# Attention inner loop rewritten to compute key-major scores, with the softmax shift folded into the contraction and a finer-grained filler

A Trainium2 kernel in Tile, reviewed for correctness before it was run.

## The reference

~~~python
import jax, jax.numpy as jnp
from jax import lax
import numpy as np
D_MODEL = 1024
BATCH = 1
SEQ = 1024
DEPTH = 2
N_HEADS = D_MODEL // 128
QK_NOPE_DIM = 64
QK_ROPE_DIM = 32
QK_HEAD_DIM = QK_NOPE_DIM + QK_ROPE_DIM
V_HEAD_DIM = 64
ATTN_WIDTH = N_HEADS * V_HEAD_DIM
Q_LORA_RANK = D_MODEL // 4
KV_LORA_RANK = D_MODEL // 4
ROPE_THETA = 10000.0
Q_BLOCK = 128
FOURIER_WIDTH = D_MODEL // 2
FOURIER_GROUP_DIM = 128
N_FOURIER_GROUPS = FOURIER_WIDTH // FOURIER_GROUP_DIM
N_BRANCHES = 2
NORM_EPS = 1e-6
IN_WIDTH = (Q_LORA_RANK + KV_LORA_RANK + QK_ROPE_DIM + ATTN_WIDTH
            + 2 * FOURIER_WIDTH + N_BRANCHES * D_MODEL)
kernel_name = "hybrid_mla_fourier_gated_encoder"
def _rms_norm(x, g):
    xf = x.astype(jnp.float32)
    y = xf * lax.rsqrt(jnp.mean(xf * xf, axis=-1, keepdims=True) + NORM_EPS)
    return (y * g.astype(jnp.float32)).astype(x.dtype)
def _rope_tables(seq_len, dtype):
    half = QK_ROPE_DIM // 2
    inv_freq = ROPE_THETA ** (-jnp.arange(half, dtype=jnp.float32) / half)
    pos = jnp.arange(seq_len, dtype=jnp.float32)
    ang = pos[:, None] * inv_freq[None, :]
    return jnp.cos(ang).astype(dtype), jnp.sin(ang).astype(dtype)
def _apply_rope(x, cos, sin):
    half = QK_ROPE_DIM // 2
    x1, x2 = x[..., :half], x[..., half:]
    c, s = cos[:, None, :], sin[:, None, :]
    return jnp.concatenate([x1 * c - x2 * s, x2 * c + x1 * s], axis=-1)
def _split_in(p):
    sizes = [Q_LORA_RANK, KV_LORA_RANK, QK_ROPE_DIM, ATTN_WIDTH,
             FOURIER_WIDTH, FOURIER_WIDTH, D_MODEL]
    idx = []
    acc = 0
    for s in sizes:
        acc += s
        idx.append(acc)
    return jnp.split(p, idx, axis=-1)
def _bidirectional_attention(q, k, v):
    b, h, s, dk = q.shape
    nb = s // Q_BLOCK
    scale = QK_HEAD_DIM ** -0.5
    qb = q.reshape(b, h, nb, Q_BLOCK, dk).transpose(2, 0, 1, 3, 4)
    def one_block(q_blk):
        sc = jnp.einsum('bhqd,bhkd->bhqk', q_blk, k).astype(jnp.float32) * scale
        p = jax.nn.softmax(sc, axis=-1)
        return jnp.einsum('bhqk,bhkd->bhqd', p.astype(v.dtype), v)
    o = lax.map(one_block, qb)
    return o.transpose(1, 2, 0, 3, 4).reshape(b, h, s, V_HEAD_DIM)
def _mla_branch(c_q, c_kv, k_pe, q_latent_g, kv_latent_g, w_uq, w_ukv,
                q_head_g, k_head_g, cos, sin):
    b, s, _ = c_q.shape
    q = (_rms_norm(c_q, q_latent_g) @ w_uq).reshape(b, s, N_HEADS, QK_HEAD_DIM)
    kv = (_rms_norm(c_kv, kv_latent_g) @ w_ukv).reshape(b, s, N_HEADS, QK_NOPE_DIM + V_HEAD_DIM)
    k_nope, v = kv[..., :QK_NOPE_DIM], kv[..., QK_NOPE_DIM:]
    k_pe_h = jnp.broadcast_to(k_pe[:, :, None, :], (b, s, N_HEADS, QK_ROPE_DIM))
    k = jnp.concatenate([k_nope, k_pe_h], axis=-1)
    q = _rms_norm(q, q_head_g)
    k = _rms_norm(k, k_head_g)
    q = jnp.concatenate([q[..., :QK_NOPE_DIM], _apply_rope(q[..., QK_NOPE_DIM:], cos, sin)], axis=-1)
    k = jnp.concatenate([k[..., :QK_NOPE_DIM], _apply_rope(k[..., QK_NOPE_DIM:], cos, sin)], axis=-1)
    o = _bidirectional_attention(q.transpose(0, 2, 1, 3), k.transpose(0, 2, 1, 3),
                                 v.transpose(0, 2, 1, 3))
    return o.transpose(0, 2, 1, 3).reshape(b, s, ATTN_WIDTH)
def _fourier_branch(u):
    b, s, _ = u.shape
    ug = u.astype(jnp.float32).reshape(b, s, N_FOURIER_GROUPS, FOURIER_GROUP_DIM)
    f = jnp.real(jnp.fft.fft2(ug, axes=(1, 3), norm='ortho'))
    return f.reshape(b, s, FOURIER_WIDTH).astype(u.dtype)
def setup_inputs(seed: int = 0) -> dict:
    key = jax.random.key(seed)
    ks = jax.random.split(key, 14)
    L, D = DEPTH, D_MODEL
    def nrm(k, shape, fan_in):
        return jax.random.normal(k, shape, jnp.float32) * fan_in ** -0.5
    def gain(k, shape):
        return 1.0 + 0.05 * jax.random.normal(k, shape, jnp.float32)
    return {
        "x": jax.random.normal(ks[0], (BATCH, SEQ, D), jnp.float32),
        "norm_g": gain(ks[1], (L, D)),
        "w_in": nrm(ks[2], (L, D, IN_WIDTH), D),
        "q_latent_g": gain(ks[3], (L, Q_LORA_RANK)),
        "kv_latent_g": gain(ks[4], (L, KV_LORA_RANK)),
        "w_uq": nrm(ks[5], (L, Q_LORA_RANK, N_HEADS * QK_HEAD_DIM), Q_LORA_RANK),
        "w_ukv": nrm(ks[6], (L, KV_LORA_RANK, N_HEADS * (QK_NOPE_DIM + V_HEAD_DIM)), KV_LORA_RANK),
        "q_head_g": gain(ks[7], (L, QK_HEAD_DIM)),
        "k_head_g": gain(ks[8], (L, QK_HEAD_DIM)),
        "w_attn_proj": nrm(ks[9], (L, ATTN_WIDTH, D), ATTN_WIDTH),
        "w_fourier_proj": nrm(ks[10], (L, FOURIER_WIDTH, D), FOURIER_WIDTH),
        "b_merge": 0.1 * jax.random.normal(ks[11], (L, N_BRANCHES, D), jnp.float32),
        "w_out": nrm(ks[12], (L, D, D), D) * (2 * DEPTH) ** -0.5,
    }
def reference(x, norm_g, w_in, q_latent_g, kv_latent_g, w_uq, w_ukv, q_head_g,
              k_head_g, w_attn_proj, w_fourier_proj, b_merge, w_out):
    _, s, _ = x.shape
    cos, sin = _rope_tables(s, x.dtype)
    for l in range(DEPTH):
        h = _rms_norm(x, norm_g[l])
        p = h @ w_in[l]
        c_q, c_kv, k_pe, z_a, u_f, z_f, g_a, g_f = _split_in(p)
        o_a = _mla_branch(c_q, c_kv, k_pe, q_latent_g[l], kv_latent_g[l], w_uq[l], w_ukv[l],
                          q_head_g[l], k_head_g[l], cos, sin)
        y_a = (o_a * jax.nn.silu(z_a)) @ w_attn_proj[l]
        y_f = (_fourier_branch(u_f) * jax.nn.silu(z_f)) @ w_fourier_proj[l]
        m = (jax.nn.sigmoid(g_a + b_merge[l, 0]) * y_a
             + jax.nn.sigmoid(g_f + b_merge[l, 1]) * y_f)
        x = x + m @ w_out[l]
    return x
_drawn_inputs = setup_inputs
def setup_inputs(seed=0):
    import zlib
    import numpy as np
    out = dict(_drawn_inputs(seed))
    spreads = {}
    factors = {'norm_g': 4.523,
     'q_latent_g': 8.0,
     'kv_latent_g': 8.0,
     'w_uq': 3.629,
     'w_ukv': 3.277,
     'q_head_g': 8.0,
     'k_head_g': 8.0,
     'w_attn_proj': 3.274,
     'b_merge': 8.0}
    for name, (base, spread) in spreads.items():
        noise = np.random.default_rng([zlib.crc32(name.encode()), seed]).standard_normal(out[name].shape)
        drawn = base * np.exp(spread * noise) if base else spread * noise
        out[name] = __import__('jax').numpy.asarray(drawn.astype(out[name].dtype))
    for name, factor in factors.items():
        out[name] = (out[name] * factor).astype(out[name].dtype)
    return out
~~~

## The kernel before

This version passed the check below.

Parts that the change does not touch are left out, as marked.

~~~python
from contextlib import ExitStack
import numpy as np
import concourse.bacc as bacc
import concourse.bass as bass
import concourse.tile as tile
from concourse import mybir
from concourse.bass_utils import run_bass_kernel_spmd
from concourse.masks import make_identity
F32 = mybir.dt.float32
F32R = mybir.dt.float32r
AF = mybir.ActivationFunctionType
ALU = mybir.AluOpType
AX = mybir.AxisListType
L, D, S, P = 2, 1024, 1024, 128
H, NOPE, ROPE, DK, DV = 8, 64, 32, 96, 64
KD = D // P
ST = S // P
NG = 4
EPS = 1e-6
CW = 544
KV = 2 * DV + ROPE
POOL_K = (0, 2, 4)
D1, D2 = 2, 4
B_ST = 3
F_PRE = (1, 2)
F_C = (0, 1, 0, 1, 0, 0, 0, 1)
F_LAT = (2, 2)
F_Q = (0, 1, 0, 1, 0, 1, 1, 0)
F_KV = (0, 0, 0, 2, 0, 3, 0, 0)
F_ATT = (0, 0, 0, 0, 2, 0, 0, 0, 0, 0, 0, 0, 0, 0, 0, 1, 0, 1, 0, 0, 0, 1, 0, 0, 0, 1, 0, 0, 0, 1, 0, 0, 0, 1, 0, 0, 0, 0, 0, 0, 0, 1, 0, 0, 0, 1, 0, 0, 0, 1, 0, 0, 0, 0, 0, 0, 0, 1, 0, 0, 0, 0, 0, 1)
B_P, B_PT, B_KT, B_PF, B_S = 6, 4, 2, 2, 3
ORD = "FVSV"
SEQ = ('u z0 T F0 z1 C0 G0 F1 z2 C1 F2 G1 C2 F3 z3 M C3 G2 G3', 'u z0 T F0 z1 C0 G0 F1 z2 C1 F2 G1 C2 F3 z3 G2 M C3 G3')
U0, ZF0, GA0, GF0 = 4, 8, 12, 20
def f(ap):
    return ap.bitcast(F32)
class Trunk:
    def __init__(self, ctx, tc, io):
        self.tc, self.nc, self.io = tc, tc.nc, io
        nc = self.nc
        self.ps_ctx = None
        pool = lambda name, bufs, **k: ctx.enter_context(tc.tile_pool(name=name, bufs=bufs, **k))
        self.const = pool("const", 1, side="left")
        self.wp = pool("wp", 2, side="left")
        self.io_p = pool("stage", B_ST, side="left")
        self.psum("p0")
        self.dram = pool("spill", 1, space=bass.MemoryType.DRAM)
        d = lambda name, shape: self.dram.tile(shape, F32, name=name)
        self.x1_d = d("x1_d", [KD, P, S])
        self.mf_d = d("mf_d", [KD, P, S])
        self.ga_d = d("ga_d", [KD, P, S])
        self.za_d = d("za_d", [H // 2, P, S])
        self.og_d = d("og_d", [H // 2, P, S])
        self.q_d = d("q_d", [P, ST, H, DK])
        self.kv_d = d("kv_d", [P, ST, H, KV])
        self.filler = None
        self.first = {}
        c = self.const
        self.ident = c.tile([P, P], F32, name="ident")
        make_identity(nc, self.ident)
        self.ones = c.tile([P, 1], F32, name="ones")
        nc.vector.memset(self.ones, 1.0)
        warm = c.tile([P, 1], F32, name="warm")
        nc.scalar.activation(warm, self.ones, AF.Square)
        self.mhalf = c.tile([P, 64], F32, name="mhalf")
        nc.gpsimd.memset(self.mhalf, -0.5)
        self.ng = c.tile([P, L, KD], F32, name="ng")
        nc.sync.dma_start(self.ng, io["norm_g"].rearrange("l p k -> p l k"))
        self.rt = c.tile([P, 4, ST, ROPE], F32, name="rt")
        self.rb = c.tile([P, S], F32, name="rb")
        self.r = c.tile([P, ST], F32, name="r")
    def constants(self):
        nc, io, c = self.nc, self.io, self.const
        self.qlg = c.tile([P, L, 2], F32, name="qlg")
        nc.sync.dma_start(self.qlg, io["q_latent_g"].rearrange("l p k -> p l k"))
        self.kvlg = c.tile([P, L, 2], F32, name="kvlg")
        nc.sync.dma_start(self.kvlg, io["kv_latent_g"].rearrange("l p k -> p l k"))
        self.bm = c.tile([P, L, 2, KD], F32, name="bm")
        nc.sync.dma_start(self.bm, io["b_merge"].rearrange("l p b k -> p l b k"))
        self.hg = c.tile([P, L, 2], F32, name="hg")
# ... lines 81 to 83 left out
        self.rg = c.tile([P, L, 2, ROPE], F32, name="rg")
# ... lines 85 to 87 left out
        self.cs = c.tile([P, 2, ST, 16], F32, name="cs")
        nc.sync.dma_start(self.cs, io["rope"].rearrange("j p t d -> p j t d"))
    def psum(self, name, tr=1, fl=3):
# ... lines 91 to 94 left out
        self.ps = self.ps_ctx.enter_context(self.tc.tile_pool(name=name, bufs=2, space=bass.MemoryType.PSUM))
    def mm_ps(self, name):
        return self.ps.tile([P, 1024], F32, tag="mm", name=name)
    def tr_ps(self, name):
        return self.ps.tile([P, 512], F32, tag="tr", bufs=self.tr_n, name=name)
    def pv_ps(self, name):
        if not self.attn:
            return self.fl_ps(name)
        return self.ps.tile([P, 512], F32, tag="pv", bufs=1, name=name)
    def fl_ps(self, name):
        return self.ps.tile([P, 512], F32, tag="fl", bufs=self.fl_n, name=name)
    def stage(self, src, name):
        t = self.io_p.tile([P, S], F32, tag="st", name=name)
        if src is not None:
            self.nc.sync.dma_start(t, src)
        return t
    def split_pool(self, src, hi, lo):
        nc = self.nc
        nc.gpsimd.tensor_scalar(hi, src, 1.0, 1.0, op0=ALU.mult, op1=ALU.mult)
        nc.gpsimd.tensor_tensor(lo, src, f(hi), op=ALU.subtract)
    def split_fast(self, src, hi, lo):
        nc = self.nc
        nc.scalar.activation(hi, src, AF.Copy)
        nc.vector.tensor_tensor(lo, src, f(hi), op=ALU.subtract)
    def wtile(self, src, K, name, rows=None):
        nc = self.nc
        raw = self.wp.tile([P, 1024], F32, tag="raw", name=f"{name}_r")
        hi = self.wp.tile([P, 1024], F32R, tag="hi", name=f"{name}_h")
        lo = self.wp.tile([P, 1024], F32R, tag="lo", name=f"{name}_l")
        n = K * P
        nc.sync.dma_start(raw[:, :n], src)
        self.split_pool(raw[:, :n], hi[:, :n], lo[:, :n])
        v = lambda t: t[:, :n].rearrange("p (k m) -> p k m", k=rows or K)
        return v(hi), v(lo)
    def wmat(self, pool, src, shape, step, name):
        nc = self.nc
        hi = pool.tile(shape, F32R, name=f"{name}_h")
        lo = pool.tile(shape, F32R, name=f"{name}_l")
        for k in range(0, shape[1], step):
            raw = self.wp.tile([P, 1024], F32, tag="raw", name=f"{name}_r{k}")
            r = raw[:, :step * shape[2]].rearrange("p (k m) -> p k m", k=step)
            nc.sync.dma_start(r, src[:, k:k + step, :])
            nc.scalar.activation(hi[:, k:k + step, :], r, AF.Copy)
            nc.vector.tensor_tensor(lo[:, k:k + step, :], r, f(hi[:, k:k + step, :]), op=ALU.subtract)
        return hi, lo
    def mm3(self, out, pairs):
        n = len(pairs)
        for i, (ah, al, bh, bl) in enumerate(pairs):
            self.nc.tensor.matmul(out, ah, bh, start=(i == 0), stop=False)
            self.nc.tensor.matmul(out, ah, bl, start=False, stop=False)
            self.nc.tensor.matmul(out, al, bh, start=False, stop=(i == n - 1))
    def fmc(self, ps, w, rhs, K, c):
        (wh, wl), (rh, rl) = w, rhs
        cs = slice(c * 512, c * 512 + 512)
        self.mm3(ps, [(wh[:, k, :], wl[:, k, :], rh[:, k, cs], rl[:, k, cs]) for k in range(K)])
    def fm(self, w, rhs, K, name):
        ps = self.mm_ps(name)
        for c in range(2):
            self.fmc(ps[:, c * 512:c * 512 + 512], w, rhs, K, c)
        return ps
    def evac(self, ps, hi, lo, scale=None):
        nc = self.nc
        if scale is None:
            nc.scalar.activation(hi, ps, AF.Copy)
            nc.vector.tensor_tensor(lo, ps, f(hi), op=ALU.subtract)
        else:
            nc.scalar.activation(hi, ps, AF.Copy, scale=scale)
            nc.vector.scalar_tensor_tensor(lo, ps, scale, f(hi), op0=ALU.mult, op1=ALU.subtract)
    def rstd(self, out, ss, n):
        nc = self.nc
        nc.vector.tensor_scalar(ss, ss, 1.0 / n, EPS, op0=ALU.mult, op1=ALU.add)
        w = 1
        for d in out.shape[1:]:
            w *= d
        nc.gpsimd.tensor_tensor(out, ss, self.mhalf[:, :w], op=ALU.pow)
    def fill(self, n=1):
        for _ in range(n):
            if self.filler is not None:
                next(self.filler, None)
    def feed(self, l, t, xt, pool, xg):
        nc = self.nc
        g = self.ng[:, l, t:t + 1]
        nc.scalar.activation(xg[0][:, t, :], xt, AF.Copy, scale=g)
        nc.vector.scalar_tensor_tensor(xg[1][:, t, :], xt, g, f(xg[0][:, t, :]), op0=ALU.mult, op1=ALU.subtract)
        if t == 0:
            self.acc = pool.tile([P, S], F32, tag="acc", bufs=1, name="acc")
            nc.scalar.activation(self.acc, xt, AF.Square)
        else:
            sq = pool.tile([P, S], F32, tag="sq", bufs=1, name=f"sq{t}")
            nc.scalar.activation(sq, xt, AF.Square)
            nc.vector.tensor_tensor(self.acc, self.acc, sq, op=ALU.add)
    def norm(self, pool):
        nc = self.nc
        ss_ps = self.pv_ps("ss_ps")
        for t in range(ST):
            nc.tensor.matmul(ss_ps[:, t:t + 1], self.acc[:, t * P:(t + 1) * P], self.ones, start=True, stop=True)
        ss = pool.tile([P, ST], F32, tag="ss", bufs=1, name="ss")
        nc.vector.tensor_copy(ss, ss_ps[:, :ST])
# ... lines 193 to 201 left out
    def tables(self, pool):
        nc = self.nc
        w = {"chan": 256, "pe": 516, "po": 512, "qo": 512, "qe": 512}
        t = pool.tile([P, 2, sum(w.values())], F32R, name="tables")
        nc.gpsimd.dma_start(t, self.io["tables"])
        alt = pool.tile([1, 1, 258], F32R, name="t_alt")
# ... lines 208 to 212 left out
        return out
    def u_products(self, l, i, xg, feed=None):
        nc = self.nc
        if i == 0:
# ... lines 217 to 241 left out
    def folded_u(self, l, xg, fp, fold):
        nc = self.nc
        mult, add, sub = ALU.mult, ALU.add, ALU.subtract
        for i in range(2):
# ... lines 246 to 248 left out
            t = lambda j, n: fp.tile([P, 512], F32, tag=f"h{j}", name=f"{n}{i}")
            r = [self.r[:, 2 * j + i:2 * j + i + 1] for j in range(4)]
            V = nc.vector
# ... lines 252 to 258 left out
            y = fp.tile([P, 4, 512], F32, tag="fy", name=f"fy{i}")
# ... lines 260 to 277 left out
    def fourier(self, g, fold, T, pool, mid):
        nc = self.nc
        add, sub = ALU.add, ALU.subtract
        V = nc.vector
        fh, fl = [self.part(fold, g, j) for j in range(2)]
        def pos(out, kind, tab, extra=False):
            tb = tab.rearrange("p j (k n) -> p j k n", k=2)
            if extra:
# ... lines 286 to 292 left out
        A = [pool.tile([P, 2, 2, P], F32R, tag=f"h{j}", name=f"A{j}_{g}") for j in range(2)]
        B = [pool.tile([P, 2, 2, P], F32R, tag=f"h{j + 2}", name=f"B{j}_{g}") for j in range(2)]
# ... lines 295 to 308 left out
    def channels(self, g, AB, T, pool, mid):
        nc = self.nc
        add, sub = ALU.add, ALU.subtract
        V = nc.vector
        A, B = AB
# ... lines 314 to 320 left out
        qs = pool.tile([P, 512], F32, tag="qs", name=f"qs{g}")
# ... lines 322 to 324 left out
        F = pool.tile([P, S], F32, tag="F", bufs=2, name=f"F{g}")
# ... lines 326 to 328 left out
    def gate(self, g, F, z, mid, gF):
        nc = self.nc
        V = nc.vector
# ... lines 332 to 336 left out
    def middle(self, m_ps, pool, mid, gF):
        nc = self.nc
        V = nc.vector
        G = pool.tile([P, NG, 2], F32, tag="G", name="G")
# ... lines 341 to 347 left out
    def phase_a(self, l, xg, fp, gF):
        nc, io = self.nc, self.io
        mult = ALU.mult
        T = None
        fold = [self.slot(f"fold{g}") for g in range(NG)]
        mid = [fp.tile([P, NG], F32R, name=f"mid{j}") for j in range(2)]
        mid += [fp.tile([P, NG], F32, name="mid2"), fp.tile([P, NG, 2], F32, name="mid3")]
        def make_z(g):
            ps = self.fm(self.wtile(io["w_fm"][l, ZF0 + g], KD, f"wz{g}"), xg, KD, f"zf{g}")
            z = fp.tile([P, S], F32, tag="z", bufs=2, name=f"zs{g}")
# ... lines 358 to 364 left out
        for step in SEQ[l].split():
            kind, g = step[0], int(step[1:] or 0)
            if kind == "u":
                self.folded_u(l, xg, fp, fold)
            elif kind == "z":
                zs[g] = make_z(g)
            elif kind == "T":
                T = self.tables(fp)
            elif kind == "F":
                ABs[g] = self.fourier(g, fold, T, fp, mid)
            elif kind == "M":
                m_ps = self.fl_ps("m_ps")[:, 0:NG]
                ch = T["chan"]
                self.mm3(m_ps, [(ch[:, 0, 0:P], ch[:, 1, 0:P], mid[0], mid[1])])
            elif kind == "C":
                Fs[g] = self.channels(g, ABs.pop(g), T, fp, mid)
            elif kind == "f":
                self.fill(g)
            elif kind == "G":
                self.gate(g, Fs.pop(g), zs.pop(g), mid, gF)
        self.middle(m_ps, fp, mid, gF)
    def fill_f(self, l, xg, gF):
        nc, io = self.nc, self.io
        for t in range(KD):
            w = self.wtile(io["w_fm"][l, GF0 + t], KD, f"wgf{t}")
            s = self.stage(None, f"sgf{t}")
            for c in range(2):
                cs = slice(c * 512, c * 512 + 512)
                ps = self.fl_ps(f"gf{t}{c}")
                self.fmc(ps, w, xg, KD, c)
                nc.vector.tensor_tensor(s[:, cs], ps, self.rb[:, cs], op=ALU.mult)
                yield
            nc.scalar.activation(s, s, AF.Sigmoid, bias=self.bm[:, l, 1, t:t + 1])
            w = self.wtile(io["w_fp"][l, t], NG, f"wyf{t}")
            for c in range(2):
                cs = slice(c * 512, c * 512 + 512)
                ps = self.fl_ps(f"yf{t}{c}")
                self.mm3(ps, [(w[0][:, k, :], w[1][:, k, :], gF[k][:, 0, cs], gF[k][:, 1, cs]) for k in range(NG)])
                nc.vector.tensor_tensor(s[:, cs], ps, s[:, cs], op=ALU.mult)
            nc.sync.dma_start(self.mf_d[t], s)
            yield
    def fill_a(self, l, xg):
        nc, io = self.nc, self.io
        for i, t, dst in [("a", t, self.za_d) for t in range(4)] + [("g", t, self.ga_d) for t in range(KD)]:
            w = self.wtile(io["w_fm"][l, t if i == "a" else GA0 + t], KD, f"w{i}a{t}")
            s = self.stage(None, f"s{i}a{t}")
            for c in range(2):
                cs = slice(c * 512, c * 512 + 512)
                ps = self.fl_ps(f"{i}a{t}{c}")
                self.fmc(ps, w, xg, KD, c)
                nc.vector.tensor_tensor(s[:, cs], ps, self.rb[:, cs], op=ALU.mult)
                if c == 1:
                    if i == "a":
                        e = self.stage(None, f"e{t}")
                        nc.scalar.activation(e, s, AF.Sigmoid)
                        nc.gpsimd.tensor_tensor(s, s, e, op=ALU.mult)
                    nc.sync.dma_start(dst[t], s)
                yield
    def load_c(self, l, half):
        a, n = ((0, 256), (256, 288))[half]
        ctx = ExitStack()
        pool = ctx.enter_context(self.tc.tile_pool(name=f"wc{l}{half}", bufs=1, side=self.os))
        self.w_c = self.wmat(pool, self.io["w_c"][l][:, :, a:a + n], [P, KD, n], 2, f"wc{half}")
        return ctx
    def latent(self, l, half, xg, w_pool, lat, cp, cb):
        tc, nc, io = self.tc, self.nc, self.io
        n = (256, 288)[half]
        ss = cp.tile([P, ST], F32, name=f"ssc{half}")
        rr = cp.tile([P, ST], F32, name=f"rrc{half}")
        wh, wl = self.w_c
        for t in range(ST):
            ts = slice(t * P, (t + 1) * P)
            ps = self.mm_ps(f"c{half}{t}")[:, :n]
            for k in range(KD):
                nc.tensor.matmul(ps, xg[0][:, k, ts], wh[:, k, :], start=(k == 0), stop=False)
                nc.tensor.matmul(ps, xg[0][:, k, ts], wl[:, k, :], start=False, stop=False)
                nc.tensor.matmul(ps, xg[1][:, k, ts], wh[:, k, :], start=False, stop=(k == KD - 1))
            nc.vector.tensor_scalar_mul(cb[:, t, :n], ps, self.r[:, t:t + 1])
            sq = cp.tile([P, 256], F32, tag="sqc", bufs=2, name=f"sqc{half}{t}")
            nc.scalar.activation(sq, cb[:, t, :256], AF.Square, accum_out=ss[:, t:t + 1])
            self.fill(F_C[t])
        w_pool.close()
        self.rstd(rr, ss, 256)
        for t in range(ST):
            nc.vector.tensor_scalar_mul(cb[:, t, 0:256], cb[:, t, 0:256], rr[:, t:t + 1])
        self.fill(F_LAT[0])
        g = (self.qlg, self.kvlg)[half]
        for k in range(2):
            for c in range(2):
                tp = self.tr_ps(f"lt{half}{k}{c}")
                for j in range(4):
                    nc.tensor.transpose(tp[:, j * P:(j + 1) * P], cb[:, c * 4 + j, k * P:(k + 1) * P], self.ident)
                cs = slice(c * 512, c * 512 + 512)
                self.evac(tp, lat[0][:, k, cs], lat[1][:, k, cs], g[:, l, k:k + 1])
        self.fill(F_LAT[1])
    def rope_tables(self, l):
# ... lines 461 to 470 left out
    def queries(self, l, lat, up):
# ... lines 472 to 474 left out
        for t in range(ST):
# ... lines 476 to 482 left out
            Q = up.tile([P, 2, 4, DK], F32, tag="Q", bufs=2, name=f"Q{t}")
            sq = up.tile([P, 2, 4, DK], F32, tag="sq", bufs=1, name=f"sqq{t}")
# ... lines 485 to 487 left out
            tmp = up.tile([P, 2, 4, ROPE], F32, tag="tmp", bufs=2, name=f"tq{t}")
# ... lines 489 to 492 left out
            ss = up.tile([P, 2, H], F32, tag="ssq", bufs=2, name=f"ssq{t}")
            nc.vector.tensor_reduce(ss[:, 0].rearrange("p (b h) -> p b h", b=2), sq, axis=AX.X, op=add)
            nc.vector.tensor_scalar(ss[:, 0], ss[:, 0], DK * EPS, None, op0=add)
            nc.gpsimd.tensor_tensor(ss[:, 1], ss[:, 0], self.mhalf[:, :H], op=ALU.pow)
            nc.vector.tensor_tensor(Q, Q, ss[:, 1].rearrange("p (b h) -> p b h", b=2).unsqueeze(3).broadcast_to([P, 2, 4, DK]), op=mult)
            nc.sync.dma_start(self.q_d[:, t].rearrange("p (b h) d -> p b h d", b=2), Q)
            self.fill(F_Q[t])
    def keys(self, l, lat, up, kpe, ssk):
        nc, io = self.nc, self.io
        mult, add = ALU.mult, ALU.add
        w = self.wmat(up, io["w_ukv"][l], [P, 2, H * 128], 1, "wukv")
        for t in range(ST):
            ts = slice(t * P, (t + 1) * P)
            ps = self.mm_ps(f"kv{t}")
            for b in range(2):
                wc = slice(b * 512, b * 512 + 512)
                self.mm3(ps[:, wc],
                         [(lat[0][:, k, ts], lat[1][:, k, ts], w[0][:, k, wc], w[1][:, k, wc]) for k in range(2)])
            pv = ps.rearrange("p (h d) -> p h d", h=H)
            R = up.tile([P, H, KV], F32, tag="KV", bufs=2, name=f"KV{t}")
            nc.scalar.activation(R[:, :, 0:128], pv, AF.Copy)
            kn = R[:, :, DV:DV + NOPE]
            sq = up.tile([P, H, NOPE], F32, tag="sq", bufs=1, name=f"sqk{t}")
            nc.scalar.activation(sq, pv[:, :, DV:128], AF.Square)
            ss = up.tile([P, 2, H], F32, tag="ssk", bufs=2, name=f"ssk{t}")
            nc.vector.tensor_reduce(ss[:, 0], sq, axis=AX.X, op=add)
            nc.vector.tensor_scalar(ss[:, 0], ss[:, 0], ssk[:, t:t + 1], None, op0=add)
            self.rstd(ss[:, 1], ss[:, 0], DK)
            rk = ss[:, 1].unsqueeze(2)
            nc.vector.tensor_tensor(kn, kn, rk.broadcast_to([P, H, NOPE]), op=mult)
            nc.gpsimd.tensor_tensor(R[:, :, 128:KV], kpe[:, t, :].unsqueeze(1).broadcast_to([P, H, ROPE]), rk.broadcast_to([P, H, ROPE]), op=mult)
            nc.sync.dma_start(self.kv_d[:, t], R)
            self.fill(F_KV[t])
    def layer(self, l, xg, x_ctx, res_d, out_d):
        tc, nc, io = self.tc, self.nc, self.io
        sub, mult, add = ALU.subtract, ALU.mult, ALU.add
        self.xs, self.os = (("right", "left"), ("left", "right"))[l % 2]
        xs, os = self.xs, self.os
        g_ctx = ExitStack()
        gp = g_ctx.enter_context(tc.tile_pool(name=f"g{l}", bufs=1, side=os))
        self.slot = lambda name: gp.tile([P, 2, S], F32R, tag="slot", bufs=NG, name=f"{name}_{l}")
        gF = []
        with tc.tile_pool(name=f"fo{l}", bufs=1, side=os) as fp:
            self.phase_a(l, xg, fp, gF)
        s_ctx = ExitStack()
        sp = s_ctx.enter_context(tc.tile_pool(name=f"s{l}", bufs=1, side=xs))
        sum_e = sp.tile([P, H, ST, 2], F32, name="sum_e")
        self.rope_tables(l)
        rt = self.rt
        with tc.tile_pool(name=f"b{l}", bufs=1, side=xs) as bp:
            kpe = bp.tile([P, ST, ROPE], F32, name="kpe")
            ssk = bp.tile([P, ST], F32, name="ssk")
            for half in range(2):
                if half == 0:
                    self.fill(F_PRE[0])
                    wcp = self.load_c(l, 0)
                else:
                    self.fill(F_PRE[1])
                with tc.tile_pool(name=f"lat{l}{half}", bufs=1, side=xs) as lp:
                    lat = [lp.tile([P, 2, S], F32R, name=f"lat{half}{j}") for j in range(2)]
                    with tc.tile_pool(name=f"c{l}{half}", bufs=1, side=xs) as cp:
                        cb = cp.tile([P, ST, 288], F32, name=f"cb{half}")
# ... lines 555 to 557 left out
                        if half:
                            kp = cb[:, :, 256:288]
                            tmp = cp.tile([P, ST, ROPE], F32, name="ktmp")
                            nc.vector.tensor_tensor(tmp, kp, kp, op=mult)
                            nc.vector.tensor_reduce(ssk, tmp, axis=AX.X, op=add)
                            nc.vector.tensor_tensor(kpe, kp, rt[:, 2], op=mult)
                            nc.vector.tensor_tensor(tmp[:, :, 0:16], kp[:, :, 16:32], rt[:, 3, :, 0:16], op=mult)
                            nc.vector.tensor_tensor(tmp[:, :, 16:32], kp[:, :, 0:16], rt[:, 3, :, 16:32], op=mult)
                            nc.vector.tensor_tensor(kpe, kpe, tmp, op=add)
                    with tc.tile_pool(name=f"u{l}{half}", bufs=1, side=xs) as up:
                        if half == 0:
                            self.queries(l, lat, up)
                        else:
                            self.keys(l, lat, up, kpe, ssk)
        for _ in self.filler:
            pass
        g_ctx.close()
        self.filler = self.fill_a(l, xg)
        a_ctx = ExitStack()
        ap = a_ctx.enter_context(tc.tile_pool(name=f"at{l}", bufs=2, side=xs))
        self.load_head(0, ap)
        self.fill(8)
        self.psum(f"pa{l}", 2, 2)
        og = self.attention(l, ap, sum_e)
        a_ctx.close()
        s_ctx.close()
        return og
    def load_head(self, h, ap):
        nc = self.nc
        Qh = ap.tile([P, ST, DK], F32, tag="Qh", bufs=1, name=f"Qh{h}")
        nc.sync.dma_start(Qh, self.q_d[:, :, h, :])
        KVh = ap.tile([P, ST, KV], F32, tag="KVh", bufs=1, name=f"KVh{h}")
        nc.sync.dma_start(KVh, self.kv_d[:, :, h, :])
        self.loaded = Qh, KVh
    def prep(self, l, h, c, ap, st):
        nc = self.nc
        if c == 0:
            Qh, KVh = self.loaded
            V = ap.tile([P, ST, 2 * DV], F32R, tag="V", name=f"V{h}")
            self.split_pool(KVh[:, :, 0:DV], V[:, :, 0:DV], V[:, :, DV:2 * DV])
            kT = [ap.tile([DK, S], F32R, tag=f"kT{j}", bufs=B_KT, name=f"kT{j}_{h}") for j in range(2)]
            for cc in range(2):
                cs = slice(cc * 512, cc * 512 + 512)
                tp = self.tr_ps(f"kt{h}{cc}")
                for j in range(4):
                    nc.tensor.transpose(tp[:DK, j * P:(j + 1) * P], KVh[:, cc * 4 + j, DV:KV], self.ident)
                self.evac(tp[:DK], kT[0][:, cs], kT[1][:, cs], self.hg[:DK, l, 1:2])
            st["Q"], st["kT"], st["V"] = Qh, kT, V
        qT = [ap.tile([DK, 512], F32R, tag=f"qT{j}", name=f"qT{j}_{h}{c}") for j in range(2)]
        if c == 1 and h + 1 < H:
            self.load_head(h + 1, ap)
        tp = self.tr_ps(f"qt{h}{c}")
        for j in range(4):
            nc.tensor.transpose(tp[:DK, j * P:(j + 1) * P], st["Q"][:, c * 4 + j, :], self.ident)
        self.evac(tp[:DK], qT[0], qT[1], self.hg[:DK, l, 0:1])
        return {"h": h, "c": c, "qT": qT, "kT": st["kT"], "V": st["V"], "P": []}
    def scores(self, u, j, ap, sum_e):
        nc = self.nc
        h, c, qT, kT = u["h"], u["c"], u["qT"], u["kT"]
        t = c * 4 + j
        js = slice(j * P, (j + 1) * P)
        halves = []
        nm2 = ap.tile([P, 2], F32, tag="nm2", bufs=4, name=f"nm2{h}{t}")
        for kc in range(2):
            ks = slice(kc * 512, kc * 512 + 512)
            s_ps = self.ps.tile([P, 512], F32, tag="s", bufs=B_S, name=f"s{h}{t}{kc}")
            self.mm3(s_ps, [(qT[0][:, js], qT[1][:, js], kT[0][:, ks], kT[1][:, ks])])
            nc.vector.tensor_reduce(nm2[:, kc:kc + 1], s_ps, axis=AX.X, op=ALU.max)
            halves.append(s_ps)
        nm = ap.tile([P, 1], F32, tag="nm", bufs=4, name=f"nm{h}{t}")
        nc.vector.tensor_reduce(nm, nm2, axis=AX.X, op=ALU.max, negate=True)
        pt = ap.tile([P, S], F32, tag="P", bufs=B_P, name=f"P{h}{t}")
        for kc in range(2):
            nc.scalar.activation(pt[:, kc * 512:kc * 512 + 512], halves[kc], AF.Exp, bias=nm, accum_out=sum_e[:, h, t, kc:kc + 1])
        u["P"].append(pt)
    def values(self, u, k, ap):
        nc = self.nc
        h, c = u["h"], u["c"]
        if k == 0:
            u["o"], u["due"], u["n"] = self.pv_ps(f"o{h}{c}"), [], 0
        if k < ST:
            tp = self.tr_ps(f"pt{h}{c}{k}")
            for j in range(4):
                nc.tensor.transpose(tp[:, j * P:(j + 1) * P], u["P"][j][:, k * P:(k + 1) * P], self.ident)
            pT = [ap.tile([P, 512], F32R, tag=f"pT{j}", bufs=B_PT, name=f"pT{j}_{h}{c}{k}") for j in range(2)]
        last = k == ST
        for kk, q, at in [x for x in u["due"] if last or x[2] <= k]:
            nc.tensor.matmul(u["o"], u["V"][:, kk, :], q[0], start=(u["n"] == 0), stop=False)
            u["n"] += 1
            nc.tensor.matmul(u["o"], u["V"][:, kk, :], q[1], start=False, stop=(u["n"] == ST))
        u["due"] = [x for x in u["due"] if not (last or x[2] <= k)]
        if k < ST:
            if k in POOL_K:
                pf = ap.tile([P, 512], F32, tag="pf", bufs=B_PF, name=f"pf{h}{c}{k}")
                nc.scalar.activation(pf, tp, AF.Copy)
                self.split_pool(pf, pT[0], pT[1])
                u["due"].append((k, pT, k + D2))
            else:
                self.evac(tp, pT[0], pT[1])
                u["due"].append((k, pT, k + D1))
    def attention(self, l, ap, sum_e):
        nc = self.nc
        units = [(h, c) for h in range(H) for c in range(2)]
        st = {}
        cur = self.prep(l, 0, 0, ap, st)
        for j in range(4):
            self.scores(cur, j, ap, sum_e)
        oU = None
        for i, (h, c) in enumerate(units):
            nxt = self.prep(l, *units[i + 1], ap, st) if i + 1 < len(units) else None
            for j in range(4):
                k = 2 * j
                for what in ORD:
                    if what == "S" and nxt:
                        self.scores(nxt, j, ap, sum_e)
                    elif what == "V":
                        self.values(cur, k, ap)
                        k += 1
                    elif what == "F":
                        self.fill(F_ATT[4 * i + j])
            self.values(cur, ST, ap)
            cs = slice(c * 512, c * 512 + 512)
            hh, hp = h % 2, h // 2
            if hh == 0 and c == 0:
                oU = ap.tile([P, S], F32, tag="oU", bufs=1, name=f"oU{hp}")
            o_ps = cur["o"]
            mine = slice(hh * DV, (hh + 1) * DV)
            rest = slice((1 - hh) * DV, (2 - hh) * DV)
            nc.scalar.activation(oU[mine, cs], o_ps[rest, :], AF.Copy)
            nc.vector.tensor_tensor(oU[mine, cs], o_ps[mine, :], oU[mine, cs], op=ALU.add)
            if hh and c:
                rinv = ap.tile([P, 2, ST], F32, tag="rinv", name=f"rinv{hp}")
                sv = sum_e[:, 2 * hp:2 * hp + 2]
                nc.vector.tensor_tensor(rinv, sv[:, :, :, 0], sv[:, :, :, 1], op=ALU.add)
                nc.vector.reciprocal(rinv, rinv)
                za = self.stage(self.za_d[hp], f"za{hp}")
                R = self.stage(None, f"R{hp}").rearrange("p (t j d) -> p t j d", t=ST, j=2)
                nc.gpsimd.tensor_scalar(R, rinv.rearrange("p j t -> p t j").unsqueeze(3).broadcast_to([P, ST, 2, DV]), 1.0, 1.0, op0=ALU.mult, op1=ALU.mult)
                for cc in range(2):
                    ccs = slice(cc * 512, cc * 512 + 512)
                    tp = self.tr_ps(f"rb{hp}{cc}")
                    for j in range(4):
                        nc.tensor.transpose(tp[:, j * P:(j + 1) * P], R[:, cc * 4 + j].rearrange("p j d -> p (j d)"), self.ident)
                    nc.vector.tensor_tensor(oU[:, ccs], tp, oU[:, ccs], op=ALU.mult)
                    nc.gpsimd.tensor_tensor(za[:, ccs], za[:, ccs], oU[:, ccs], op=ALU.mult)
                if hp < H // 2 - 1:
                    nc.sync.dma_start(self.og_d[hp], za)
            cur = nxt
        return za
    def merge(self, l, og3, x_ctx, res_d, out_d):
        tc, nc, io = self.tc, self.nc, self.io
        sub, mult, add = ALU.subtract, ALU.mult, ALU.add
        for _ in self.filler:
            pass
        self.psum(f"pm{l}")
        x_ctx.close()
        xs, os = self.xs, self.os
        m_ctx = ExitStack()
        mp = m_ctx.enter_context(tc.tile_pool(name=f"m{l}", bufs=1, side=xs))
        with tc.tile_pool(name=f"og{l}", bufs=1, side=os) as op_:
            oG = [op_.tile([P, 4, S], F32R, name=f"oG{j}") for j in range(2)]
            mT = [mp.tile([P, KD, S], F32R, name=f"mT{j}") for j in range(2)]
            for t in range(4):
                o = self.stage(self.og_d[t], f"og{t}") if t < 3 else og3
                nc.scalar.activation(oG[0][:, t, :], o, AF.Copy)
                nc.vector.tensor_tensor(oG[1][:, t, :], o, f(oG[0][:, t, :]), op=sub)
            for t in range(KD):
                sa = op_.tile([P, S], F32, tag="sa", bufs=2, name=f"sa{t}")
                nc.sync.dma_start(sa, self.ga_d[t])
                nc.scalar.activation(sa, sa, AF.Sigmoid, bias=self.bm[:, l, 0, t:t + 1])
                mf = self.stage(self.mf_d[t], f"mfl{t}")
                ps = self.fm(self.wtile(io["w_ap"][l, t], 4, f"wa{t}"), oG, 4, f"ya{t}")
                nc.vector.tensor_tensor(sa, ps, sa, op=mult)
                nc.vector.tensor_tensor(sa, sa, mf, op=add)
                nc.scalar.activation(mT[0][:, t, :], sa, AF.Copy)
                nc.vector.tensor_tensor(mT[1][:, t, :], sa, f(mT[0][:, t, :]), op=sub)
        last = l + 1 == L
        n_ctx = ExitStack()
        if not last:
            xp = n_ctx.enter_context(tc.tile_pool(name=f"x{l + 1}", bufs=1, side=os))
            xg = [xp.tile([P, KD, S], F32R, name=f"xg{l + 1}{j}") for j in range(2)]
        with tc.tile_pool(name=f"xo{l}", bufs=1, side=xs) as op_:
            for t in range(KD):
                xr = self.stage(res_d[t], f"xr{t}")
                ps = self.fm(self.wtile(io["w_o"][l, t], KD, f"wo{t}"), mT, KD, f"xo{t}")
                dst = out_d[t] if last else self.x1_d[t]
                for cs in (slice(0, 512), slice(512, S)) if last and t == KD - 1 else (slice(0, S),):
                    nc.vector.tensor_tensor(xr[:, cs], ps[:, cs], xr[:, cs], op=add)
                    nc.sync.dma_start(dst[:, cs], xr[:, cs])
                if not last:
                    self.feed(l + 1, t, xr, op_, xg)
            if not last:
                self.norm(op_)
        m_ctx.close()
        return None if last else (xg, n_ctx)
    def run(self):
        tc, nc, io = self.tc, self.nc, self.io
        x_ctx = ExitStack()
        xp = x_ctx.enter_context(tc.tile_pool(name="x0", bufs=1, side="right"))
        xg = [xp.tile([P, KD, S], F32R, name=f"xg0{j}") for j in range(2)]
        raw = self.wp.tile([P, 1024], F32, tag="raw", name="wu0_r")
        wu = [self.wp.tile([P, 1024], F32R, tag=t, name=f"wu0_{t}") for t in ("hi", "lo")]
# ... lines 760 to 765 left out
        with tc.tile_pool(name="x0s", bufs=1, side="left") as p:
            def feed(k):
                t = p.tile([P, S], F32, tag="x", bufs=8, name=f"x{k}")
# ... lines 769 to 788 left out
ORDER = _order()
# ... lines 790 to 843 left out
def kernel(**inputs):
# ... lines 845 to 848 left out
    io = {k: nc.dram_tensor(f"in_{k}", a.shape, mybir.dt.from_np(a.dtype), kind="ExternalInput").ap() for k, a in arrays.items()}
    io["out"] = nc.dram_tensor("out_0", (KD, P, S), F32, kind="ExternalOutput").ap()
# ... lines 851 to 857 left out
~~~

## The change

The rewrite computes each score block with keys on partitions, so the exponentials feed the value product directly and the transposes of the probabilities disappear. A cheap hi×hi pass finds each query's maximum. Its negative enters the score matmul as four extra contraction rows, block-diagonal in `qT[0]`, against rows of ones in `kone`. Row sums come from a GpSimd accumulation over key blocks followed by a matmul with `ones`. The gate filler now yields every two contraction steps, so its matmuls spread more evenly between attention steps.

~~~diff
--- before.py
+++ after.py
@@ -18,19 +18,18 @@
 NG = 4
 EPS = 1e-6
 CW = 544
 KV = 2 * DV + ROPE
-POOL_K = (0, 2, 4)
-D1, D2 = 2, 4
 B_ST = 3
 F_PRE = (1, 2)
 F_C = (0, 1, 0, 1, 0, 0, 0, 1)
 F_LAT = (2, 2)
 F_Q = (0, 1, 0, 1, 0, 1, 1, 0)
 F_KV = (0, 0, 0, 2, 0, 3, 0, 0)
-F_ATT = (0, 0, 0, 0, 2, 0, 0, 0, 0, 0, 0, 0, 0, 0, 0, 1, 0, 1, 0, 0, 0, 1, 0, 0, 0, 1, 0, 0, 0, 1, 0, 0, 0, 1, 0, 0, 0, 0, 0, 0, 0, 1, 0, 0, 0, 1, 0, 0, 0, 1, 0, 0, 0, 0, 0, 0, 0, 1, 0, 0, 0, 0, 0, 1)
-B_P, B_PT, B_KT, B_PF, B_S = 6, 4, 2, 2, 3
-ORD = "FVSV"
+F_ATT = (1, 0, 1, 1, 0, 1, 0, 1)
+PEAKS = (0, 2, 2, 2, 2, 0, 0, 0)
+LAG = 2
+B_PT, B_E, B_S = 4, 4, 3
 SEQ = ('u z0 T F0 z1 C0 G0 F1 z2 C1 F2 G1 C2 F3 z3 M C3 G2 G3', 'u z0 T F0 z1 C0 G0 F1 z2 C1 F2 G1 C2 F3 z3 G2 M C3 G3')
 U0, ZF0, GA0, GF0 = 4, 8, 12, 20
 def f(ap):
     return ap.bitcast(F32)
@@ -146,8 +145,15 @@
     def fmc(self, ps, w, rhs, K, c):
         (wh, wl), (rh, rl) = w, rhs
         cs = slice(c * 512, c * 512 + 512)
         self.mm3(ps, [(wh[:, k, :], wl[:, k, :], rh[:, k, cs], rl[:, k, cs]) for k in range(K)])
+    def fmk(self, ps, w, rhs, K, c, k0, n):
+        (wh, wl), (rh, rl) = w, rhs
+        cs = slice(c * 512, c * 512 + 512)
+        for k in range(k0, k0 + n):
+            self.nc.tensor.matmul(ps, wh[:, k, :], rh[:, k, cs], start=(k == 0), stop=False)
+            self.nc.tensor.matmul(ps, wh[:, k, :], rl[:, k, cs], start=False, stop=False)
+            self.nc.tensor.matmul(ps, wl[:, k, :], rh[:, k, cs], start=False, stop=(k == K - 1))
     def fm(self, w, rhs, K, name):
         ps = self.mm_ps(name)
         for c in range(2):
             self.fmc(ps[:, c * 512:c * 512 + 512], w, rhs, K, c)
@@ -410,9 +416,12 @@
             s = self.stage(None, f"s{i}a{t}")
             for c in range(2):
                 cs = slice(c * 512, c * 512 + 512)
                 ps = self.fl_ps(f"{i}a{t}{c}")
-                self.fmc(ps, w, xg, KD, c)
+                for k in range(0, KD, 2):
+                    self.fmk(ps, w, xg, KD, c, k, 2)
+                    if k < KD - 2:
+                        yield
                 nc.vector.tensor_tensor(s[:, cs], ps, self.rb[:, cs], op=ALU.mult)
                 if c == 1:
                     if i == "a":
                         e = self.stage(None, f"e{t}")
@@ -533,11 +542,8 @@
         self.slot = lambda name: gp.tile([P, 2, S], F32R, tag="slot", bufs=NG, name=f"{name}_{l}")
         gF = []
         with tc.tile_pool(name=f"fo{l}", bufs=1, side=os) as fp:
             self.phase_a(l, xg, fp, gF)
-        s_ctx = ExitStack()
-        sp = s_ctx.enter_context(tc.tile_pool(name=f"s{l}", bufs=1, side=xs))
-        sum_e = sp.tile([P, H, ST, 2], F32, name="sum_e")
         self.rope_tables(l)
         rt = self.rt
         with tc.tile_pool(name=f"b{l}", bufs=1, side=xs) as bp:
             kpe = bp.tile([P, ST, ROPE], F32, name="kpe")
@@ -575,13 +581,12 @@
         self.filler = self.fill_a(l, xg)
         a_ctx = ExitStack()
         ap = a_ctx.enter_context(tc.tile_pool(name=f"at{l}", bufs=2, side=xs))
         self.load_head(0, ap)
-        self.fill(8)
+        self.fill(16)
         self.psum(f"pa{l}", 2, 2)
-        og = self.attention(l, ap, sum_e)
+        og = self.attention(l, ap)
         a_ctx.close()
-        s_ctx.close()
         return og
     def load_head(self, h, ap):
         nc = self.nc
         Qh = ap.tile([P, ST, DK], F32, tag="Qh", bufs=1, name=f"Qh{h}")
@@ -594,117 +599,149 @@
         if c == 0:
             Qh, KVh = self.loaded
             V = ap.tile([P, ST, 2 * DV], F32R, tag="V", name=f"V{h}")
             self.split_pool(KVh[:, :, 0:DV], V[:, :, 0:DV], V[:, :, DV:2 * DV])
-            kT = [ap.tile([DK, S], F32R, tag=f"kT{j}", bufs=B_KT, name=f"kT{j}_{h}") for j in range(2)]
+            kT = [self.kone[h % 2], ap.tile([DK, S], F32R, tag="kTl", bufs=2, name=f"kTl_{h}")]
             for cc in range(2):
                 cs = slice(cc * 512, cc * 512 + 512)
                 tp = self.tr_ps(f"kt{h}{cc}")
                 for j in range(4):
                     nc.tensor.transpose(tp[:DK, j * P:(j + 1) * P], KVh[:, cc * 4 + j, DV:KV], self.ident)
-                self.evac(tp[:DK], kT[0][:, cs], kT[1][:, cs], self.hg[:DK, l, 1:2])
+                self.evac(tp[:DK], kT[0][:DK, cs], kT[1][:, cs], self.hg[:DK, l, 1:2])
             st["Q"], st["kT"], st["V"] = Qh, kT, V
-        qT = [ap.tile([DK, 512], F32R, tag=f"qT{j}", name=f"qT{j}_{h}{c}") for j in range(2)]
+        qT = [ap.tile([(DK + 4, DK)[j], 512], F32R, tag=f"qT{j}", name=f"qT{j}_{h}{c}") for j in range(2)]
         if c == 1 and h + 1 < H:
             self.load_head(h + 1, ap)
         tp = self.tr_ps(f"qt{h}{c}")
         for j in range(4):
             nc.tensor.transpose(tp[:DK, j * P:(j + 1) * P], st["Q"][:, c * 4 + j, :], self.ident)
-        self.evac(tp[:DK], qT[0], qT[1], self.hg[:DK, l, 0:1])
-        return {"h": h, "c": c, "qT": qT, "kT": st["kT"], "V": st["V"], "P": []}
-    def scores(self, u, j, ap, sum_e):
-        nc = self.nc
-        h, c, qT, kT = u["h"], u["c"], u["qT"], u["kT"]
-        t = c * 4 + j
-        js = slice(j * P, (j + 1) * P)
-        halves = []
-        nm2 = ap.tile([P, 2], F32, tag="nm2", bufs=4, name=f"nm2{h}{t}")
-        for kc in range(2):
-            ks = slice(kc * 512, kc * 512 + 512)
-            s_ps = self.ps.tile([P, 512], F32, tag="s", bufs=B_S, name=f"s{h}{t}{kc}")
-            self.mm3(s_ps, [(qT[0][:, js], qT[1][:, js], kT[0][:, ks], kT[1][:, ks])])
-            nc.vector.tensor_reduce(nm2[:, kc:kc + 1], s_ps, axis=AX.X, op=ALU.max)
-            halves.append(s_ps)
-        nm = ap.tile([P, 1], F32, tag="nm", bufs=4, name=f"nm{h}{t}")
-        nc.vector.tensor_reduce(nm, nm2, axis=AX.X, op=ALU.max, negate=True)
-        pt = ap.tile([P, S], F32, tag="P", bufs=B_P, name=f"P{h}{t}")
-        for kc in range(2):
-            nc.scalar.activation(pt[:, kc * 512:kc * 512 + 512], halves[kc], AF.Exp, bias=nm, accum_out=sum_e[:, h, t, kc:kc + 1])
-        u["P"].append(pt)
-    def values(self, u, k, ap):
+        self.evac(tp[:DK], qT[0][:DK], qT[1], self.hg[:DK, l, 0:1])
+        mx = ap.tile([P, 4, 2], F32, tag="mx", name=f"mx{h}{c}")
+        return {"h": h, "c": c, "qT": qT, "kT": st["kT"], "V": st["V"], "mx": mx, "m": 0, "due": []}
+    def peaks(self, u, n):
+        nc = self.nc
+        for _ in range(n):
+            t, kc = divmod(u["m"], 2)
+            u["m"] += 1
+            ps = self.tr_ps(f"m{u['h']}{u['c']}{t}{kc}")
+            nc.tensor.matmul(ps, u["qT"][0][:DK, t * P:(t + 1) * P], u["kT"][0][:DK, kc * 512:kc * 512 + 512], start=True, stop=True)
+            nc.vector.tensor_reduce(u["mx"][:, t, kc:kc + 1], ps, axis=AX.X, op=ALU.max)
+    def shift(self, u):
+        nc = self.nc
+        nm = self.nm[(2 * u["h"] + u["c"]) % 2]
+        nc.vector.tensor_reduce(nm[:, DK:DK + 4], u["mx"], axis=AX.X, op=ALU.max, negate=True)
+        tp = self.tr_ps(f"nm{u['h']}{u['c']}")
+        nc.tensor.transpose(tp[:, 0:P], nm, self.ident)
+        r = slice(DK, DK + 4)
+        nc.vector.tensor_tensor(u["qT"][0][r].rearrange("p (j n) -> p j n", j=4),
+                                tp[r, 0:P].unsqueeze(1).broadcast_to([4, 4, P]),
+                                self.ident[r, r].unsqueeze(2).broadcast_to([4, 4, P]), op=ALU.mult)
+    def scores(self, u, k, ap):
+        nc = self.nc
+        qT, kT = u["qT"], u["kT"]
+        name = f"{u['h']}{u['c']}{k}"
+        ks = slice(k * P, (k + 1) * P)
+        s_ps = self.ps.tile([P, 512], F32, tag="s", bufs=B_S, name=f"s{name}")
+        nc.tensor.matmul(s_ps, kT[0][:, ks], qT[0], start=True, stop=False)
+        nc.tensor.matmul(s_ps, kT[0][:DK, ks], qT[1], start=False, stop=False)
+        nc.tensor.matmul(s_ps, kT[1][:, ks], qT[0][:DK], start=False, stop=True)
+        E = ap.tile([P, 512], F32, tag="E", bufs=B_E, name=f"E{name}")
+        nc.scalar.activation(E, s_ps, AF.Exp)
+        pT = [ap.tile([P, 512], F32R, tag=f"pT{j}", bufs=B_PT, name=f"pT{j}_{name}") for j in range(2)]
+        nc.scalar.activation(pT[0], E, AF.Copy)
+        nc.vector.tensor_tensor(pT[1], E, f(pT[0]), op=ALU.subtract)
+        if k == 0:
+            u["E0"] = E
+        elif k == 1:
+            u["acc"] = ap.tile([P, 512], F32, tag="eacc", name=f"eacc{name}")
+            nc.gpsimd.tensor_tensor(u["acc"], u.pop("E0"), E, op=ALU.add)
+        else:
+            nc.gpsimd.tensor_tensor(u["acc"], u["acc"], E, op=ALU.add)
+        u["due"].append((k, pT))
+    def values(self, u):
+        nc = self.nc
+        k, pT = u["due"].pop(0)
+        if k == 0:
+            u["o"] = self.pv_ps(f"o{u['h']}{u['c']}")
+        nc.tensor.matmul(u["o"], u["V"][:, k, :], pT[0], start=(k == 0), stop=False)
+        nc.tensor.matmul(u["o"], u["V"][:, k, :], pT[1], start=False, stop=(k == ST - 1))
+        return k == ST - 1
+    def close_unit(self, u, ap, st):
         nc = self.nc
         h, c = u["h"], u["c"]
-        if k == 0:
-            u["o"], u["due"], u["n"] = self.pv_ps(f"o{h}{c}"), [], 0
-        if k < ST:
-            tp = self.tr_ps(f"pt{h}{c}{k}")
+        cs = slice(c * 512, c * 512 + 512)
+        hh, hp = h % 2, h // 2
+        if hh == 0 and c == 0:
+            st["oU"] = ap.tile([P, S], F32, tag="oU", bufs=2, name=f"oU{hp}")
+            st["rinv"] = ap.tile([P, 2, ST], F32, tag="rinv", name=f"rinv{hp}")
+        oU, rinv, o_ps = st["oU"], st["rinv"], u["o"]
+        mine = slice(hh * DV, (hh + 1) * DV)
+        rest = slice((1 - hh) * DV, (2 - hh) * DV)
+        nc.scalar.activation(oU[mine, cs], o_ps[rest, :], AF.Copy)
+        nc.vector.tensor_tensor(oU[mine, cs], o_ps[mine, :], oU[mine, cs], op=ALU.add)
+        sp = self.tr_ps(f"se{h}{c}")
+        for j in range(4):
+            nc.tensor.matmul(sp[:, j:j + 1], u["acc"][:, j * P:(j + 1) * P], self.ones, start=True, stop=True)
+        nc.vector.reciprocal(rinv[:, hh, c * 4:c * 4 + 4], sp[:, 0:4])
+        if not (hh and c):
+            return
+        za = self.stage(self.za_d[hp], f"za{hp}")
+        R = self.stage(None, f"R{hp}").rearrange("p (t j d) -> p t j d", t=ST, j=2)
+        nc.gpsimd.tensor_scalar(R, rinv.rearrange("p j t -> p t j").unsqueeze(3).broadcast_to([P, ST, 2, DV]), 1.0, 1.0, op0=ALU.mult, op1=ALU.mult)
+        st["end"] = (hp, oU, za, R)
+    def close_pair(self, st):
+        nc = self.nc
+        hp, oU, za, R = st.pop("end")
+        for cc in range(2):
+            ccs = slice(cc * 512, cc * 512 + 512)
+            tp = self.tr_ps(f"rb{hp}{cc}")
             for j in range(4):
-                nc.tensor.transpose(tp[:, j * P:(j + 1) * P], u["P"][j][:, k * P:(k + 1) * P], self.ident)
-            pT = [ap.tile([P, 512], F32R, tag=f"pT{j}", bufs=B_PT, name=f"pT{j}_{h}{c}{k}") for j in range(2)]
-        last = k == ST
-        for kk, q, at in [x for x in u["due"] if last or x[2] <= k]:
-            nc.tensor.matmul(u["o"], u["V"][:, kk, :], q[0], start=(u["n"] == 0), stop=False)
-            u["n"] += 1
-            nc.tensor.matmul(u["o"], u["V"][:, kk, :], q[1], start=False, stop=(u["n"] == ST))
-        u["due"] = [x for x in u["due"] if not (last or x[2] <= k)]
-        if k < ST:
-            if k in POOL_K:
-                pf = ap.tile([P, 512], F32, tag="pf", bufs=B_PF, name=f"pf{h}{c}{k}")
-                nc.scalar.activation(pf, tp, AF.Copy)
-                self.split_pool(pf, pT[0], pT[1])
-                u["due"].append((k, pT, k + D2))
-            else:
-                self.evac(tp, pT[0], pT[1])
-                u["due"].append((k, pT, k + D1))
-    def attention(self, l, ap, sum_e):
-        nc = self.nc
+                nc.tensor.transpose(tp[:, j * P:(j + 1) * P], R[:, cc * 4 + j].rearrange("p j d -> p (j d)"), self.ident)
+            nc.vector.tensor_tensor(oU[:, ccs], tp, oU[:, ccs], op=ALU.mult)
+            nc.gpsimd.tensor_tensor(za[:, ccs], za[:, ccs], oU[:, ccs], op=ALU.mult)
+        if hp < H // 2 - 1:
+            nc.sync.dma_start(self.og_d[hp], za)
+        return za
+    def attention(self, l, ap):
+        nc = self.nc
+        r = slice(DK, DK + 4)
+        self.kone = [ap.tile([DK + 4, S], F32R, tag=f"kone{j}", bufs=1, name=f"kone{j}") for j in range(2)]
+        self.nm = [ap.tile([P, P], F32, tag=f"nm{j}", bufs=1, name=f"nm{j}") for j in range(2)]
+        for j in range(2):
+            nc.vector.memset(f(self.kone[j])[r], 1.0)
+            nc.gpsimd.memset(self.nm[j], 0.0)
         units = [(h, c) for h in range(H) for c in range(2)]
         st = {}
         cur = self.prep(l, 0, 0, ap, st)
-        for j in range(4):
-            self.scores(cur, j, ap, sum_e)
-        oU = None
+        self.peaks(cur, 8)
+        self.fill(6)
+        self.shift(cur)
+        prev = None
         for i, (h, c) in enumerate(units):
-            nxt = self.prep(l, *units[i + 1], ap, st) if i + 1 < len(units) else None
-            for j in range(4):
-                k = 2 * j
-                for what in ORD:
-                    if what == "S" and nxt:
-                        self.scores(nxt, j, ap, sum_e)
-                    elif what == "V":
-                        self.values(cur, k, ap)
-                        k += 1
-                    elif what == "F":
-                        self.fill(F_ATT[4 * i + j])
-            self.values(cur, ST, ap)
-            cs = slice(c * 512, c * 512 + 512)
-            hh, hp = h % 2, h // 2
-            if hh == 0 and c == 0:
-                oU = ap.tile([P, S], F32, tag="oU", bufs=1, name=f"oU{hp}")
-            o_ps = cur["o"]
-            mine = slice(hh * DV, (hh + 1) * DV)
-            rest = slice((1 - hh) * DV, (2 - hh) * DV)
-            nc.scalar.activation(oU[mine, cs], o_ps[rest, :], AF.Copy)
-            nc.vector.tensor_tensor(oU[mine, cs], o_ps[mine, :], oU[mine, cs], op=ALU.add)
-            if hh and c:
-                rinv = ap.tile([P, 2, ST], F32, tag="rinv", name=f"rinv{hp}")
-                sv = sum_e[:, 2 * hp:2 * hp + 2]
-                nc.vector.tensor_tensor(rinv, sv[:, :, :, 0], sv[:, :, :, 1], op=ALU.add)
-                nc.vector.reciprocal(rinv, rinv)
-                za = self.stage(self.za_d[hp], f"za{hp}")
-                R = self.stage(None, f"R{hp}").rearrange("p (t j d) -> p t j d", t=ST, j=2)
-                nc.gpsimd.tensor_scalar(R, rinv.rearrange("p j t -> p t j").unsqueeze(3).broadcast_to([P, ST, 2, DV]), 1.0, 1.0, op0=ALU.mult, op1=ALU.mult)
-                for cc in range(2):
-                    ccs = slice(cc * 512, cc * 512 + 512)
-                    tp = self.tr_ps(f"rb{hp}{cc}")
-                    for j in range(4):
-                        nc.tensor.transpose(tp[:, j * P:(j + 1) * P], R[:, cc * 4 + j].rearrange("p j d -> p (j d)"), self.ident)
-                    nc.vector.tensor_tensor(oU[:, ccs], tp, oU[:, ccs], op=ALU.mult)
-                    nc.gpsimd.tensor_tensor(za[:, ccs], za[:, ccs], oU[:, ccs], op=ALU.mult)
-                if hp < H // 2 - 1:
-                    nc.sync.dma_start(self.og_d[hp], za)
-            cur = nxt
-        return za
+            nxt = None
+            for k in range(ST):
+                self.fill(F_ATT[k])
+                self.scores(cur, k, ap)
+                if k == 0 and i + 1 < len(units):
+                    nxt = self.prep(l, *units[i + 1], ap, st)
+                if nxt:
+                    self.peaks(nxt, PEAKS[k])
+                if k < LAG:
+                    if prev and self.values(prev):
+                        self.close_unit(prev, ap, st)
+                        prev = None
+                else:
+                    self.values(cur)
+                if k == 5 and "end" in st:
+                    self.close_pair(st)
+                if nxt and k == 7:
+                    self.shift(nxt)
+            prev, cur = cur, nxt
+        while not self.values(prev):
+            pass
+        self.close_unit(prev, ap, st)
+        self.fill(2)
+        return self.close_pair(st)
     def merge(self, l, og3, x_ctx, res_d, out_d):
         tc, nc, io = self.tc, self.nc, self.io
         sub, mult, add = ALU.subtract, ALU.mult, ALU.add
         for _ in self.filler:
~~~

## The check

The check is the build for the chip, then a run in the instruction-level simulator with its race detector on. The run must end, and the outputs must be finite and agree with the reference within bounds. The ways it can end:

A. it passes
B. a data race: two accesses to the same memory (SBUF, PSUM or DRAM) that nothing orders, a PSUM bank conflict among them
C. a semaphore race: a wait that different increments can meet, or an increment or clear that is not ordered with a wait and can change what the wait sees
D. deadlock or hang: instructions wait on each other for ever, whether the build finds the cycle, the simulator stops, or the run times out
E. NaN or inf turns up in an output or on the way
F. wrong values: finite, but they differ from the reference by more than the check allows
G. a read of memory that was never written or still holds another tile's data, or an access out of bounds
H. the build refuses the kernel: no space, an operand or instruction that the hardware rules do not allow, or a check of the builder such as low-precision accumulation
I. the chip stops the program with an error

## The review, before the run

**Shift rows.** `tensor_reduce(nm[:, DK:DK + 4], u["mx"], ..., negate=True)` puts block t's negated maximum in column 96+t. The transpose moves it to `tp[96+t, n]`. The multiply by `self.ident[r, r]` fills `qT[0][96+p, j*128+n]` with that value only where p = j. All 4×512 cells are written.
- Against ones, each query receives exactly its own shift.
- The second and third matmuls use `[:DK]`, so the shift is added once.
- `nm` is fully cleared before its transpose, so no unwritten value enters.
- `PEAKS` sums to 8 before `shift` at k = 7, so all of `mx` is written.

**Numerics.** The maximum omits the lo terms and is rounded to F32R. The same shifted value serves every key block and the row sum, so it cancels. Scores reach a few hundred, so the shift is off by a fraction of one and exp cannot overflow. The sum stays near one or above.

**Key and value order.** `kT` column block k and `V[:, k, :]` both come from `KVh[:, k]`. The hi/lo halves of `o` are combined as before.

**Lag and PSUM.** Trips 2–7 consume blocks 0–5. The next unit's trips 0 and 1 consume 6 and 7, then `close_unit` runs. The single `pv` bank is first rewritten at trip 2, after its readers. Banks: s 3 + tr 2 + fl 2 + pv 1 = 8. The four `start=True` column matmuls into `sp` are single-shot. The Trainium skill's "PSUM — Partial Sum Buffer" says a start clears bits, not data, so the earlier columns survive.

**SBUF reuse.**
- `eacc` has two slots. The previous unit's sum is read at trip 1, when the second slot is first written, so two suffice.
- `pT` holds about three of its four slots.
- `E0` lives one trip beyond its own, within the four `E` slots.
- `kone[(h + 1) % 2]` is rewritten for head h+1 only after head h−1's scores, and Tile tracks that order. Its rows 96–99 are never overwritten.
- `V`, `kTl` and `qT` need two copies and have two.
- Removing `P`, `pf` and `sum_e` saves more space than `E`, `eacc` and the second `oU` add.

**Filler.** There are 4 yields per half, 8 per tile, 96 in all. `fill(16)` ends on a tile boundary, so no accumulation group is open when `self.psum` swaps pools. Then 6 + 16×5 + 2 = 88 exceeds the 80 left, and an exhausted generator is tolerated. The `za_d` tiles finish at yields 8, 16, 24 and 32; 32 is reached after two units. The first read is at unit 4, so no DRAM read precedes its write.

**Stage slots.** Between `close_unit` and `close_pair`, `za` and `R` hold two of three. Only the gate filler runs then, needing one for `s`. The sigmoid tile `e` belongs to the earlier phase. No cycle over slots appears.

**Partition rules.** The memset and the shift product start at partition 96 with four rows. The product has one PSUM and one SBUF input, both at 96. A contraction of 100 rows fits the array.

**Least trusted place.** `nc.vector.memset(f(self.kone[j])[r], 1.0)` writes an F32R matmul operand through an F32 view. Every other shown write of an F32R tile has an F32R output: activations, subtracts, the GpSimd multiply, the shift product and the table DMA. The Trainium skill's "DMA: Bandwidth & Descriptors" says a float32r destination always casts, so the type carries a rounding meaning. The value 1.0 is exact, so arithmetic cannot suffer. A build rule that every producer of an F32R operand must itself write F32R would refuse this line. Nothing shown states such a rule, and nothing shown excludes it.

Chances: A 0.56, B 0.03, C 0.01, D 0.04, E 0.02, F 0.04, G 0.03, H 0.26, I 0.01.

Forecast: A

## The result

The version passed the check. It also gave the right result on a Trainium2 chip.

## Which parts matter

Each of these was run through the same check:

- the change without its part at lines 414 to 539 (from `self.fmc(ps, w, xg, KD, c)`) of the kernel before: was refused by the build ("FailWithoutRetryException: tile pool 's0' is still open when its TileContext ends; release it before the context ends (for a tc.tile(), call free() on the tile) /   line 888, in kernel: with tile.TileContext(nc) as tc, ExitStack() as ctx:")

## Why

Several of the riskiest places are closed by code that is shown. The pass in the simulator and the right result on the chip agree with that reading, but they do not test any one place alone.

**The shift rows.** `nm[:, DK:DK + 4]` puts block t's negated maximum in column 96+t, and the transpose moves it to row 96+t. The product with `self.ident[r, r]` keeps it only where the row index equals the query block. Against the ones in `kone` rows 96–99, each query receives one shift. The other two matmuls use `qT[1]` and `qT[0][:DK]`, so it is added once. Leaving out the `self.ident[r, r]` factor would have added all four rows' entries to each query and given wrong shifts (not run).

**Why an approximate maximum is enough.** `peaks` multiplies hi by hi only, and the shift is rounded again when it enters the F32R tile `qT[0]`. The same rounded value serves all eight key blocks of a query. `acc` is summed from the same `E` tiles that feed `pT`, so the factor cancels. A shift that changed with the key block would not cancel (not run).

**The split accumulation group.** `fmk` keys its flags to the whole contraction: `start=(k == 0)` and `stop=(k == K - 1)`. Each call covers two steps and other matmuls can run between calls. A flag written as `start=(k == k0)` would have discarded the partial sum at each of the three calls after the first (not run). An `fl` tile of 512 F32 values is 2 KiB, one full bank, so no start in another tile clears its bits.

**The pool swap.** A half now yields four times and a tile eight times, so `fill(16)` stops after two complete tiles. `self.psum(f"pa{l}", 2, 2)` therefore replaces the pool with no gate group open. A count off the multiple of four would have paused inside a group whose `ps` belonged to the old pool (not run).

**Order through DRAM.** The four `za_d` tiles are written within the first 32 yields: 16, then 6, then 5 for each of units 0 and 1. The first read is in `close_unit` for head 1, second half, which runs in unit 4, trip 1.

**The lag.** Trips 2–7 consume blocks 0–5, and trips 0 and 1 of the next unit consume 6 and 7. `close_unit` reads `o` at trip 1, before the next `k == 0` value matmul takes the single `pv` slot at trip 2. `due` holds at most three entries, against `B_PT` of 4. At trip 1 the running unit's `eacc` and the previous one's are both live, and the pool gives two.

**The ones rows.** `nc.vector.memset(f(self.kone[j])[r], 1.0)` fills F32R operand rows through an F32 view. The build accepted it, and 1.0 is exact in both forms. Later writes to `kone` go to `[:DK]` only.

**The run with a part left out.** That run restored the coarse filler and the opening of `s_ctx`, while the rest of the change still dropped `s_ctx.close()`. The build refused it because pool `s0` stayed open. This shows that removing the opening and removing the close belong together. Since the build stopped there, it says nothing of the finer filler, the shift or the lag. The evidence also does not settle how large the error in the approximate maximum is, or whether the spare slots are needed.

## On a chip

The chip run is reported right, so little is left open for these inputs; speed is not shown. One thing a chip adds is leftover `has_written` bits from an earlier kernel, which the Trainium skill's "PSUM — Partial Sum Buffer" says persist. The code shown answers it, since each accumulation group in the changed lines begins with a matmul carrying `start=True`.

## The review in hindsight

The forecast was right. The step that decided it was following the shift from column 96+t through the transpose to the block-diagonal rows. With it went the argument that the shift "cancels", because value product and row sum share the same `E`. The counts for the lag, `eacc`, `pv` and the filler's 96 yields also hold against the code.

There are two weak spots. The review never examined `fmk`, though it splits an accumulation group across yields and is a natural place for a lost partial sum. The line `start=(k == 0)`, together with the one-bank size of an `fl` tile, would have closed it.

The statement that the shift is "off by a fraction of one" was given without any width for F32R. The result needs less than that: that neither exp nor the sums overflow, and that the terms which carry a query's sum do not underflow.

The doubt about the F32 view of `kone` was fair, since no line shown settled it and the review said so. The review put 0.26 on a refused build, and the build accepted the line.

## What to carry to other kernels

When a matmul accumulation is split so that other work can run between its pieces, check that the start and stop flags refer to the whole contraction and that no other group shares its bank and quadrant; a start clears the bits of the whole bank in the quadrants it writes. When a generator's yields become finer, recount every fixed number of steps against pool swaps and DRAM reads. Remove the opening and the closing of a pool together: the run that kept only the opening was refused by the build.
